# A change to a kernel

A Trainium2 kernel in Tile. Each change is traced through the code before it is run; then its result is given, and at the end why.

## The inputs

From the reference program:

~~~python
D_MODEL = 1024
BATCH = 1
SEQ = 2048
DEPTH = 1
CTX_LEN = 256
GRID_W = 64
D_MIX = D_MODEL
D_CONV = D_MIX // 4
CONV_K = 31
D_SSM = D_MIX // 2
SSM_HEAD_DIM = 64
SSM_HEADS = D_SSM // SSM_HEAD_DIM
SSM_GROUPS = 2
SSM_STATE = 128
SSM_CONV_K = 4
SSM_CHUNK = 64
D_XBC = D_SSM + 2 * SSM_GROUPS * SSM_STATE
D_POOL = D_MIX - D_CONV - D_SSM
POOL_WINDOWS = (2, 4, 8, 16)
POOL_GROUP = D_POOL // len(POOL_WINDOWS)
D_FF = 2816
FFN_K = 3
IN_SPLITS = (D_CONV, 2 * D_CONV, 2 * D_CONV + D_SSM, 2 * D_CONV + D_SSM + D_XBC, 2 * D_CONV + D_SSM + D_XBC + 2 * SSM_HEADS)
IN_COLS = IN_SPLITS[-1] + D_POOL
N_MOD = 6
DEEPNORM_ALPHA = (2.0 * DEPTH) ** 0.25
DEEPNORM_BETA = (8.0 * DEPTH) ** -0.25
LN_EPS = 1e-5
RMS_EPS = 1e-5
DT_MIN = 1e-3
DT_MAX = 1e-1
kernel_name = 'hybrid_conv_ssd_pool_dit_block'
F32 = jnp.float32
~~~

The reference program's inputs, by name, type and shape:

~~~text
x: float32 [1, 2048, 1024]
c: float32 [1, 1024]
ctx: float32 [1, 256, 1024]
c_ctx: float32 [1024]
w_mod: float32 [1, 1024, 6144]
b_mod: float32 [1, 6144]
w_in: float32 [1, 1024, 2320]
conv_dw_w: float32 [1, 31, 256]
conv_dw_b: float32 [1, 256]
conv_ln_g: float32 [1, 256]
conv_ln_b: float32 [1, 256]
conv_pw_w: float32 [1, 256, 256]
conv_pw_b: float32 [1, 256]
ssm_conv_w: float32 [1, 2, 4, 1024]
ssm_conv_b: float32 [1, 2, 1024]
ssm_dt_bias: float32 [1, 2, 8]
ssm_A_log: float32 [1, 2, 8]
ssm_D: float32 [1, 2, 8]
ssm_norm_g: float32 [1, 512]
pool_w: float32 [1, 4, 64, 64]
pool_scale: float32 [1, 256]
w_out: float32 [1, 1024, 1024]
ln1_g: float32 [1, 1024]
ln1_b: float32 [1, 1024]
w_up: float32 [1, 1024, 5632]
ffn_dw_w: float32 [1, 3, 3, 2816]
ffn_dw_b: float32 [1, 2816]
w_down: float32 [1, 2816, 1024]
ln2_g: float32 [1, 1024]
ln2_b: float32 [1, 1024]
~~~

## The kernel

This version passes the check below. Parts that the changes do not touch are left out, as marked.

~~~python
from contextlib import ExitStack
import concourse.bass as bass
import concourse.tile as tile
from concourse import mybir
from concourse.masks import make_identity
F32 = mybir.dt.float32
F32R = mybir.dt.float32r
AL = mybir.AluOpType
AF = mybir.ActivationFunctionType
PSUM = bass.MemoryType.PSUM
P = 128
SEQ = 2048
CTX = 256
D = 1024
KD = D // P
DSSM = 512
DFF = 2816
NF = DFF // P
CH = 512
NCH = SEQ // CH
NSUB = CH // P
HEADS = 8
TAPS = 31
ALPHA = 2.0 ** 0.25
LN_EPS = 1e-5
RMS_EPS = 1e-5
GW = 64
SB = 2
CUT = 704
YB = 3
LAG = TAPS // 2
COLS = [
# ... lines 33 to 36 left out
COFF = {}
# ... lines 38 to 41 left out
NCOL = _o
class Kern:
    def __init__(self, tc, t, scratch):
        self.tc, self.nc, self.t, self.s = tc, tc.nc, t, scratch
    def run(self):
        tc, t = self.tc, self.t
        with ExitStack() as es:
            self.cp = es.enter_context(tc.tile_pool(name="cp", bufs=1))
            self.wp = es.enter_context(tc.tile_pool(name="wp", bufs=2))
            self.lp = es.enter_context(tc.tile_pool(name="lp", bufs=2))
            ea, eb = ExitStack(), ExitStack()
            self.banks(ea, (("mm", 3), ("cc", 1), ("si", 1), ("so", 2), ("lo", 1)))
            self.consts()
            self.cbs = ExitStack()
            e1, e2, e3, e4, e5 = (ExitStack() for _ in range(5))
            self.sp = e1.enter_context(tc.tile_pool(name="sp", bufs=2, side="right"))
            self.ssd_consts()
            self.pc = e5.enter_context(tc.tile_pool(name="pc", bufs=2, side="right"))
            self.mod_first()
            self.p1 = e4.enter_context(tc.tile_pool(name="p1", bufs=2))
            e7 = ExitStack()
            self.ph = e7.enter_context(tc.tile_pool(name="ph", bufs=12))
            self.sd = [self.p1, self.p1]
            tail, side = self.sweep1()
            e5.close()
            e7.close()
            self.p2 = e2.enter_context(self.right("p2"))
            self.ngr = self.row(self.p2, t["norm_row"], "ngr")
            cat = [None] * 8
            with self.right("ss") as self.sd[1]:
                for _ in self.merge(tail, self.bwd(NCH - 1, cat, NSUB), side):
                    pass
            e4.close()
            ea.close()
            self.banks(eb, (("mm", 3), ("cv", 2), ("si", 1), ("so", 1), ("lo", 1)))
            self.p3 = e3.enter_context(tc.tile_pool(name="p3", bufs=2, reuse_waits="tile"))
            for _ in self.mix(NCH - 1, cat):
                pass
            self.ffn_pre()
            hs = self.ffn_h2(NCH - 1)
            for c in reversed(range(1, NCH)):
                side = self.back(c - 1)
                for f, _ in enumerate(self.ffn_up(c, hs)):
                    next(side, None)
                    if c == NCH - 1 or f % 2:
                        next(side, None)
                for _ in side:
                    pass
                hs = self.ffn_h2(c - 1)
            e2.close()
            e1.close()
            self.pd = es.enter_context(tc.tile_pool(name="pd", bufs=1, side="right", reuse_waits="tile"))
            wd = []
            for f, _ in enumerate(self.ffn_up(0, hs)):
                if f % 2:
                    wd.append(self.down_w(0, f // 2))
            e3.close()
            eb.close()
            self.dn = es.enter_context(tc.tile_pool(name="dn", bufs=8, space=PSUM, reuse_waits="tile"))
            self.p4 = es.enter_context(tc.tile_pool(name="p4", bufs=2, reuse_waits="tile"))
            self.ffn_rows()
            self.ffn_down(wd)
    def right(self, name):
        return self.tc.tile_pool(name=name, bufs=2, side="right", reuse_waits="tile")
    def merge(self, *gens):
        gens = list(gens)
        while gens:
            for g in list(gens):
                if next(g, gens) is gens:
                    gens.remove(g)
            yield
    def banks(self, es, what):
        for n, b in what:
            setattr(self, n, es.enter_context(self.tc.tile_pool(name=n, bufs=b, space=PSUM, reuse_waits="tile")))
    def bank(self, pool, name):
        return pool.tile([P, 512], F32, tag="b", name=name)
    def col(self, n, i):
        return self.cols[:, COFF[n] + i : COFF[n] + i + 1]
    def split(self, src, hi, lo):
        nc = self.nc
        nc.scalar.activation(hi, src, AF.Copy)
        nc.gpsimd.tensor_tensor(lo, src, hi.bitcast(F32), AL.subtract)
    def load_w(self, src, name):
        w = self.wp.tile([P, 1024], F32, tag="wraw", name=f"wr_{name}")
        hi = self.wp.tile([P, 1024], F32R, tag="whi", name=f"wh_{name}", bufs=3)
        lo = self.wp.tile([P, 1024], F32R, tag="wlo", name=f"wl_{name}", bufs=3)
        self.nc.sync.dma_start(w.rearrange("p (k t) -> p k t", k=2) if len(src.shape) == 3 else w, src)
        self.split(w, hi, lo)
        return hi, lo
    def mm3(self, out, a, b, first, last):
        nc = self.nc
        nc.tensor.matmul(out, a[0], b[0], start=first, stop=False)
        nc.tensor.matmul(out, a[0], b[1], start=False, stop=False)
        nc.tensor.matmul(out, a[1], b[0], start=False, stop=last)
    def rstd(self, out, var, pool, n, name, scale=1.0, eps=LN_EPS, np_=P):
        nc = self.nc
        v = pool.tile([P, n], F32, tag=f"rv{n}", name=f"rv_{name}")[:np_]
        nc.vector.tensor_scalar(v, var, scale, eps, AL.mult, AL.add)
        r = pool.tile([P, n], F32, tag=f"rr{n}", name=f"rr_{name}")[:np_]
        nc.gpsimd.tensor_tensor(r, v, self.mhalf[:np_, 0:1].to_broadcast([np_, n]), AL.pow)
        q = pool.tile([P, n], F32, tag=f"rq{n}", name=f"rq_{name}")[:np_]
        nc.vector.tensor_tensor(q, r, r, AL.mult)
        nc.vector.tensor_tensor(q, q, v, AL.mult)
        nc.vector.tensor_scalar(q, q, -0.5, 1.5, AL.mult, AL.add)
        nc.vector.tensor_tensor(out, r, q, AL.mult)
    def consts(self):
        nc, cp, t = self.nc, self.cp, self.t
        self.cols = cp.tile([P, NCOL], F32, name="cols")
        nc.sync.dma_start(self.cols, t["cols"])
        self.ident = cp.tile([P, P], F32, name="ident")
        make_identity(nc, self.ident)
        self.mhalf = cp.tile([P, 1], F32, name="mhalf")
        nc.gpsimd.memset(self.mhalf, -0.5)
        self.modc = cp.tile([P, 16, 2], F32, name="modc")
        self.modc2 = cp.tile([P, 32], F32, name="modc2")
        self.h2s = cp.tile([P, 8], F32, name="h2s")
        self.h2b = cp.tile([P, 8], F32, name="h2b")
        self.s = dict(self.s)
    def ssd_consts(self):
        nc, sp, t = self.nc, self.sp, self.t
        one = dict(bufs=1)
        self.tri = sp.tile([P, 2, P], F32, name="tri", **one)
        self.ones = sp.tile([P, P], F32, name="ones", **one)
# ... lines 165 to 168 left out
        self.drow = sp.tile([P, 2, 8], F32, name="drow", **one)
        nc.sync.dma_start(self.drow, t["d_rows"].unsqueeze(0).to_broadcast([P, 2, 8]))
        self.dtb = sp.tile([P, 16], F32, name="dtb", **one)
        nc.sync.dma_start(self.dtb, t["dt_rows"][0:1, :].to_broadcast([P, 16]))
        self.Arow = sp.tile([P, 16], F32, name="Arow", **one)
# ... lines 174 to 176 left out
        self.acol = {}
        self.state = [None, None]
    def mod_first(self):
        nc, tc, cp, t = self.nc, self.tc, self.cp, self.t
        self.scol = cp.tile([P, 8, 2], F32, name="scol")
        nc.scalar.activation(self.scol.rearrange("p k m -> p (k m)"), self.cols[:, COFF["cs"] : COFF["cs"] + 16], AF.Silu)
        mc = self.modc.rearrange("p (g j) m -> p g j m", g=2)
        bm = self.cols[:, COFF["bmod"] : COFF["bmod"] + 16].rearrange("p (g j) -> p g j", g=2)
        with tc.tile_pool(name="pm", bufs=2) as pm:
            for q in range(2):
                js = slice(4 * q, 4 * q + 4)
                bank = self.bank(self.mm, f"mod{q}")
                acc = [pm.tile([P, 512], F32, tag=f"ma{m}", name=f"ma{q}_{m}", bufs=1) for m in range(2)]
                for k in range(KD):
                    w = pm.tile([P, 1024], F32, tag="wm", name=f"wm{q}_{k}", bufs=8)
                    nc.sync.dma_start(w, t["w_mod"][q, k])
                    nc.tensor.matmul(bank[0:2, :], self.scol[:, k, :], w[:, 512:1024], start=(k == 0), stop=(k == KD - 1))
                    for m in range(2):
                        sk = self.scol[:, k, m : m + 1]
                        if k == 0:
                            nc.vector.tensor_scalar(acc[m], w[:, 0:512], sk, 0.0, AL.mult, AL.add)
                        else:
                            nc.vector.scalar_tensor_tensor(acc[m], w[:, 0:512], sk, acc[m], AL.mult, AL.add)
                row = pm.tile([2, 512], F32, tag="mrow", name=f"mrow{q}")
                nc.scalar.activation(row, bank[0:2, :], AF.Copy)
                tp = self.bank(self.si, f"modT{q}")
                for j in range(4):
                    nc.tensor.transpose(tp[:, 2 * j : 2 * j + 2], row[:, j * P : (j + 1) * P], self.ident[0:2, 0:2])
                    for m in range(2):
                        o = 8 + 4 * j + 2 * m
                        nc.tensor.matmul(tp[:, o : o + 2], acc[m][:, j * P : (j + 1) * P], self.ones[:, 0:2], start=True, stop=True)
                bq = [bm[:, g, js].unsqueeze(2).to_broadcast([P, 4, 2]) for g in range(2)]
                nc.vector.tensor_tensor(mc[:, 0, js, :], tp[:, 8:24].rearrange("p (j m b) -> p j m b", m=2, b=2)[:, :, :, 0], bq[0], AL.add)
                nc.vector.scalar_tensor_tensor(mc[:, 1, js, :], tp[:, 0:8].rearrange("p (j m) -> p j m", m=2), 1.0, bq[1], AL.add, AL.add)
    def mod_half(self, q):
        nc, t, p1 = self.nc, self.t, self.p1
        acc = self.bank(self.lo, f"macp{q}")
        tot = self.p1.tile([P, 512], F32, tag="c31", name=f"macc{q}", bufs=3)
        for k in range(KD):
            w = self.p1.tile([P, 512], F32, tag="c31", name=f"wm2_{q}_{k}", bufs=3)
            nc.sync.dma_start(w, t["w_mod2"][q, k])
            sk = self.scol[:, k, 0:1]
            if k == 0:
                nc.vector.tensor_scalar(acc, w, sk, 0.0, AL.mult, AL.add)
            else:
                nc.vector.scalar_tensor_tensor(tot if k == KD - 1 else acc, w, sk, acc, AL.mult, AL.add)
        ps = self.bank(self.lo, f"modp{q}")
        for j in range(4):
            nc.tensor.matmul(ps[:, 2 * j : 2 * j + 2], tot[:, j * P : (j + 1) * P], self.ones[:, 0:2], start=True, stop=True)
        nc.vector.tensor_tensor(
            self.modc2[:, 4 * q : 4 * q + 4], ps[:, 0:8].rearrange("p (j m) -> p j m", m=2)[:, :, 0],
            self.cols[:, COFF["bmod"] + 16 + 4 * q : COFF["bmod"] + 20 + 4 * q], AL.add)
    def mod_finish(self):
        nc = self.nc
        s1 = self.modc2[:, 16:24]
        nc.vector.tensor_scalar(s1, s1, 1.0, 1.0, AL.mult, AL.add)
        g1 = self.cols[:, COFF["ln1_g"] : COFF["ln1_g"] + 8]
        b1 = self.cols[:, COFF["ln1_b"] : COFF["ln1_b"] + 8]
        nc.vector.tensor_tensor(self.h2s, s1, g1, AL.mult)
        nc.vector.tensor_tensor(self.h2b, s1, b1, AL.mult)
        nc.vector.tensor_tensor(self.h2b, self.h2b, self.modc2[:, 8:16], AL.add)
        self.g1a = self.cp.tile([P, 8], F32, name="g1a")
        nc.vector.tensor_scalar(self.g1a, self.modc2[:, 0:8], 1.0 / ALPHA, 0.0, AL.mult, AL.add)
        for r, o in ((1, 24),):
            tp = self.bank(self.mm, f"grT{r}")
            nc.tensor.transpose(tp[0:8, 0:P], self.modc2[:, o : o + 8], self.ident)
            gr = self.p1.tile([8, P], F32, tag="grow", name=f"grow{r}", bufs=1)
            nc.vector.tensor_copy(gr, tp[0:8, 0:P])
            nc.sync.dma_start(self.s[f"g{r + 1}"][0].rearrange("(a b) -> a b", b=P), gr)
    def make_h(self, src, n, m, name):
        nc, p1 = self.nc, self.p1
        hs = []
        for k in range(KD):
            x = self.pc.tile([P, 512], F32, tag="xr", name=f"x_{name}_{k}", bufs=3)
            nc.sync.dma_start(x[:, :n], src(k))
            hi = self.ph.tile([P, 512], F32R, tag="hhi", name=f"hhi_{name}_{k}", bufs=8)
            lo = self.ph.tile([P, 512], F32R, tag="hlo", name=f"hlo_{name}_{k}", bufs=8)
            nc.scalar.activation(x[:, :n], x[:, :n], AF.Identity, bias=self.modc[:, k, m : m + 1], scale=self.modc[:, 8 + k, m : m + 1])
            self.split(x[:, :n], hi[:, :n], lo[:, :n])
            hs.append((hi, lo))
        return hs
    def proj(self, w, hs, n, name, order=tuple(range(KD))):
        ps = self.bank(self.mm, f"ps_{name}")
        for k in order:
            a = [v[:, k * P : (k + 1) * P] for v in w]
            self.mm3(ps[:, :n], a, [v[:, :n] for v in hs[k]], k == order[0], k == order[-1])
        return ps
    def conv4(self, out, raw, lo, n, d, j, name):
        nc = self.nc
        acc = self.pc.tile([P, 515], F32, tag="cacc", name=f"ca_{name}", bufs=3)
        base = COFF["sc_w"] + (d * 8 + j) * 4
        for k in range(4):
            off = lo + (k if d == 0 else 3 - k)
            wk = self.cols[:, base + k : base + k + 1]
            if k == 0:
                nc.scalar.activation(acc[:, :n], raw[:, off : off + n], AF.Identity, bias=self.col("sc_b", d * 8 + j), scale=wk)
            else:
                nc.vector.scalar_tensor_tensor(acc[:, :n], raw[:, off : off + n], wk, acc[:, :n], AL.mult, AL.add)
        nc.scalar.activation(out, acc[:, :n], AF.Silu)
    def dt_path(self, hs, n, key, name):
        nc, sp = self.nc, self.sp
# ... lines 278 to 281 left out
        raw = self.p1.tile([40, 512], F32, tag="dtraw", name=f"dtr_{name}", bufs=1)
# ... lines 283 to 287 left out
        def tl(tag, cols=64, bufs=1):
            return (self.p1 if tag[2] == "_" else sp).tile([P, cols], F32, tag=tag, name=f"{tag}_{name}", bufs=bufs)
        x, e, q, s_, s2 = tl("dt_x"), tl("dt_e"), tl("dt_q"), tl("dt_s"), tl("dt_s2")
        V = nc.vector
# ... lines 292 to 312 left out
        def v4(v):
            return v.rearrange("p (d s h) -> p d s h", d=2, s=ns)
# ... lines 315 to 327 left out
        exf = sp.tile([P, 3, w], F32, tag=f"ex{key}", name=f"ex_{name}", bufs=1)
# ... lines 329 to 335 left out
        if key == "x":
            return None
        rows = self.p1.tile([32, 2, P], F32, tag="arows", name=f"ar_{name}", bufs=1)
        V.tensor_copy(rows[0:nh], cps[0:nh, 256:512].rearrange("p (d l) -> p d l", d=2))
        return rows
    def ssd_in(self, d, key, s, ui, off, want_y, name):
# ... lines 342 to 344 left out
        def hb(v):
            return v.unsqueeze(2).to_broadcast([P, 8, 64])
        def h3(v):
            return v.rearrange("p (h e) -> p h e", h=8)
        r = {}
        if want_y:
            E = self.sd[d].tile([P, 8, P], F32, tag="E", name=f"E_{name}", bufs=SB)
# ... lines 352 to 361 left out
        btm = self.sd[d].tile([P, 256], F32, tag="btm", name=f"btm_{name}", bufs=SB)
        nc.scalar.activation(btm, bps[:, 0:256], AF.Copy)
        if want_y:
            gtm = self.sd[d].tile([P, 2, P], F32, tag="gtm", name=f"gtm_{name}", bufs=2)
# ... lines 366 to 372 left out
        xde = self.sd[d].tile([P, 512], F32, tag="xde", name=f"xde_{name}", bufs=SB)
        nc.vector.tensor_tensor(h3(xde), h3(xps), hb(ex[:, 2, d, s, :]), AL.mult)
        if want_y:
            xdt = self.sd[d].tile([P, 512], F32, tag="xdt", name=f"xdt_{name}", bufs=SB)
            nc.vector.tensor_tensor(h3(xdt), h3(xps), hb(dt[:, d, s, :]), AL.mult)
            xD = self.sd[d].tile([P, 512], F32, tag="xD", name=f"xD_{name}", bufs=SB)
# ... lines 379 to 384 left out
    def ssd_out(self, d, key, s, r, name):
        nc, sp = self.nc, self.sp
        dt, cum, ex = self.acol[key]
        def hb(v):
            return v.unsqueeze(2).to_broadcast([P, 8, 64])
        def h3(v):
            return v.rearrange("p (h e) -> p h e", h=8)
# ... lines 392 to 395 left out
        new = (sp if d else self.p1).tile([P, 512], F32, tag=f"state{d}", name=f"state_{name}")
        if st is None:
            nc.vector.tensor_copy(new, sps)
        else:
# ... lines 400 to 402 left out
        if "E" not in r:
            return None
        yo = self.bank(self.so, f"yo_{name}")
        for g in range(2):
            nc.tensor.matmul(yo[:, g * 256 : (g + 1) * 256], r["C"][g], st[:, g * 256 : (g + 1) * 256], start=True, stop=True)
        y = self.sd[d].tile([P, 512], F32, tag="y", name=f"y_{name}", bufs=NSUB if d else 2)
# ... lines 409 to 415 left out
    def ctx_part(self):
        nc, t, p1 = self.nc, self.t, self.p1
        n = CTX
        hs = self.make_h(lambda k: t["ctxT"][k], n, 1, "ctx")
        uf = []
        for j in range(6):
            ps = self.proj(self.load_w(t["w_x"][j], f"cx{j}"), hs, n, f"cx{j}")
            raw = self.pc.tile([P, 518], F32, tag="raw", name=f"raw_cx{j}", bufs=3)
# ... lines 424 to 426 left out
            f = self.p1.tile([P, 512], F32, tag="uf", name=f"uf_cx{j}", bufs=8)
# ... lines 428 to 432 left out
            for d, s, o in ((0, i, i * P), (1, 1 - i, n + (1 - i) * P)):
                nm = f"c{d}_{i}"
                self.ssd_out(d, "x", s, self.ssd_in(d, "x", s, uf, o, False, nm), nm)
    def sweep1(self):
        nc, t, p1 = self.nc, self.t, self.p1
        wd = self.pc.tile([P, 512], F32, tag="xr", name="wd_raw", bufs=3)[:, 0:320].rearrange("p (k c) -> p k c", k=8)
        nc.sync.dma_start(wd, t["w_dt"])
        hi = p1.tile([P, 8, 40], F32R, name="wd_hi", bufs=1)
        lo = p1.tile([P, 8, 40], F32R, name="wd_lo", bufs=1)
        self.split(wd, hi, lo)
        self.wdt = (hi, lo)
        self.pw = self.sp.tile([P, 2, 256], F32, name="pw", bufs=1)
        nc.sync.dma_start(self.pw, t["conv_pw_w"].rearrange("(k p) c -> p k c", p=P))
        self.plw = self.sp.tile([P, 2, P], F32, name="plw", bufs=1)
        nc.sync.dma_start(self.plw, t["pool_w"])
        self.pedge = self.sp.tile([P, 2, 16], F32, name="pedge", bufs=1)
        nc.sync.dma_start(self.pedge, t["pool_edge"])
        self.ctx_part()
        self.hal = None
        zero = p1.tile([P, LAG], F32, name="zero", bufs=1)
        nc.gpsimd.memset(zero, 0.0)
        for q in range(4):
            for o in (0, LAG + SEQ):
                nc.sync.dma_start(self.s["br"][q, :, o : o + LAG], zero)
        side = self.mods()
        for c in range(NCH):
            side = self.chunk(c, side)
        return side
    def mods(self):
        for q in range(8):
            self.mod_half(q)
            yield
        self.mod_finish()
    def scan_fwd(self, c, uf):
        ins = {}
        def fwd(s):
            ins[s] = self.ssd_in(0, c, s, uf, s * P, True, f"f{c}_{s}")
        def out(s):
            y = self.ssd_out(0, c, s, ins[s], f"f{c}_{s}")
            self.nc.sync.dma_start(self.s[f"yf{c}"][s * P : (s + 1) * P, :], y)
        fwd(0)
        yield
        for s in range(NSUB):
            if s + 1 < NSUB:
                fwd(s + 1)
                yield
            out(s)
            yield
    def chunk(self, c, side):
        nc, t, p1 = self.nc, self.t, self.p1
        n = CH
        last = c == NCH - 1
        def tick():
            next(side, None)
        hs = self.make_h(lambda k: t["xT"][k, :, c * CH : (c + 1) * CH], n, 0, f"c{c}")
        rows = self.dt_path(hs, n, c, f"c{c}")
        for d in range(2):
            nc.sync.dma_start(self.s[f"arow{c}"][d].rearrange("s h l -> (s h) l"), rows[:, d, :])
        tick()
        for _ in self.glu(c, hs):
            tick()
        conv = self.branches(c if last else c - 1, p1, self.cc) if c else None
        if c:
            side = self.merge(side, conv, conv)
        for _ in self.ppool(c, hs):
            tick()
        for _ in self.zproj(c, hs):
            tick()
        if c and not last:
            for _ in side:
                pass
        hal = None if last else p1.tile([P, 8, 3], F32, tag="hal", name=f"hal{c}")
        uf = [None] * 8
        for j in (4, 5, 6, 7, 0, 1, 2, 3):
            ps = self.proj(self.load_w(t["w_x"][j], f"x{c}_{j}"), hs, n, f"x{c}_{j}")
            raw = self.pc.tile([P, 518], F32, tag="raw", name=f"raw{c}_{j}", bufs=3)
            if c == 0:
                nc.gpsimd.memset(raw[:, 0:3], 0.0)
            else:
                nc.gpsimd.tensor_copy(raw[:, 0:3], self.hal[:, j, :])
            nc.scalar.activation(raw[:, 3:515], ps, AF.Copy)
            if last:
                nc.gpsimd.memset(raw[:, 515:518], 0.0)
            else:
                nc.gpsimd.tensor_copy(hal[:, j, :], raw[:, 512:515])
            f = self.p1.tile([P, 512], F32, tag="uf", name=f"uf{c}_{j}", bufs=8)
            self.conv4(f, raw, 0, n, 0, j, f"f{c}_{j}")
            uf[j] = f
            b = self.pc.tile([P, 515], F32, tag="ubc", name=f"ub{c}_{j}", bufs=2)
            i0 = 3 if c == 0 else 0
            m = 515 - i0 if last else 512 - i0
            self.conv4(b[:, :m], raw, i0, m, 1, j, f"b{c}_{j}")
            t0 = c * CH - 3 + i0
            nc.sync.dma_start(self.s["ub"][j, :, t0 : t0 + m], b[:, :m])
            if c == 0:
                tick()
        self.hal = hal
        if c == 0:
            for _ in side:
                pass
        scan = self.scan_fwd(c, uf)
        return (scan, conv) if last else scan
    def glu(self, c, hs):
        nc, t, p1, n = self.nc, self.t, self.p1, CH
        gl = p1.tile([P, 2, CH], F32, tag="gl", name=f"gl{c}")
        for j in range(2):
            pg = self.proj(self.load_w(t["w_x"][10 + j], f"g{c}_{j}"), hs, n, f"g{c}_{j}")
            sg = p1.tile([P, 512], F32, tag="z", name=f"sg{c}_{j}")
            yield
            nc.scalar.activation(sg, pg, AF.Tanh, scale=0.5)
            nc.vector.tensor_scalar(sg, sg, 0.5, 0.5, AL.mult, AL.add)
            pv = self.proj(self.load_w(t["w_x"][8 + j], f"a{c}_{j}"), hs, n, f"a{c}_{j}")
            nc.vector.tensor_tensor(gl[:, j, :], pv, sg, AL.mult)
            nc.sync.dma_start(self.s["br"][j, :, LAG + c * CH : LAG + (c + 1) * CH], gl[:, j, :])
            yield
    def ppool(self, c, hs):
        nc, t, p1, n = self.nc, self.t, self.p1, CH
        pb = p1.tile([P, 2, CH], F32, tag="gl", name=f"pb{c}")
        for j in range(2):
            pp = self.proj(self.load_w(t["w_x"][12 + j], f"p{c}_{j}"), hs, n, f"p{c}_{j}")
            nc.scalar.activation(pb[:, j, :], pp, AF.Copy)
            nc.sync.dma_start(self.s["br"][2 + j, :, LAG + c * CH : LAG + (c + 1) * CH], pb[:, j, :])
            yield
    def zproj(self, c, hs):
        nc, t, p1, n = self.nc, self.t, self.p1, CH
        zt = []
        for j in range(4):
            pz = self.proj(self.load_w(t["w_x"][14 + j], f"z{c}_{j}"), hs, n, f"z{c}_{j}")
            z = p1.tile([P, 512], F32, tag="zt", name=f"zt{c}_{j}", bufs=4)
            nc.scalar.activation(z, pz, AF.Copy)
            zt.append(z)
            yield
        for i in range(4):
            tp = self.bank(self.lo, f"zT{c}_{i}")
            for j in range(4):
                nc.tensor.transpose(tp[:, j * P : (j + 1) * P], zt[j][:, i * P : (i + 1) * P], self.ident)
            z = p1.tile([P, 512], F32, tag="z", name=f"zs{c}_{i}", bufs=2)
            nc.scalar.activation(z, tp, AF.Silu)
            nc.sync.dma_start(self.s[f"zs{c}"][i * P : (i + 1) * P, :], z)
            yield
    def branches(self, c, cb, bank):
        nc = self.nc
        t0 = c * CH
        def win(q):
            b = cb.tile([P, 2, CH + 2 * LAG], F32, tag="win", name=f"win{c}_{q}", bufs=1)
            nc.sync.dma_start(b, self.s["br"][2 * q : 2 * q + 2, :, t0 : t0 + CH + 2 * LAG].rearrange("j p t -> p j t"))
            return b
        yield from self.conv_branch(c, cb, win(0), bank)
        b = win(1)
        for j in range(2):
            self.pool_branch(c, cb, b, j)
            yield
    def keep(self, cb, ps, c, q, **kw):
        y = cb.tile([P, 512], F32, tag="cvt", name=f"ya{c}_{q}")
        self.nc.scalar.activation(y, ps, **kw)
        self.nc.sync.dma_start(self.s[f"yac{c}"][q], y)
    def conv_branch(self, c, cb, gl, bank):
        nc = self.nc
        accs = []
        for j in range(2):
            w = [self.col("dw_w", j * TAPS + k) for k in range(TAPS)]
            out = cb.tile([P, CH], F32, tag="c31", name=f"c31_{c}_{j}", bufs=3)
            acc = self.bank(bank, f"c31p_{c}_{j}") if bank else out
            nc.scalar.activation(acc, gl[:, j, 0:CH], AF.Identity, bias=self.col("dw_b", j), scale=w[0])
            for k in range(1, TAPS):
                nc.vector.scalar_tensor_tensor(out if k == TAPS - 1 else acc, gl[:, j, k : k + CH], w[k], acc, AL.mult, AL.add)
                if k % 6 == 0:
                    yield
            accs.append(out)
        mv = self.lp.tile([P, 4, 2], F32, tag="cmv", name=f"cmv{c}")
        cv = []
        for q in (0, 2):
            tp = self.bank(self.lo, f"ct{c}_{q}")
            for s in range(2):
                for j in range(2):
                    o = s * 256 + j * P
                    nc.tensor.transpose(tp[:, o : o + P], accs[j][:, (q + s) * P : (q + s + 1) * P], self.ident)
            v = cb.tile([P, 512], F32, tag="cvt", name=f"ctv{c}_{q}")
            nc.scalar.activation(v, tp, AF.Copy)
            for s in range(2):
                x = v[:, s * 256 : (s + 1) * 256]
                cv.append(x)
                st = self.lp.tile([P, 6], F32, tag="cst", name=f"cst{c}_{q}_{s}")
                nc.vector.bn_stats(st, x)
                nc.vector.bn_aggr(mv[:, q + s, :], st)
        rs = self.lp.tile([P, 4], F32, tag="crs", name=f"crs{c}")
        self.rstd(rs, mv[:, :, 1], self.lp, 4, f"c{c}")
        for s in range(4):
            nc.vector.tensor_scalar(cv[s], cv[s], mv[:, s, 0:1], rs[:, s : s + 1], AL.subtract, AL.mult)
        yield
        for j in range(2):
            bt = self.bank(self.lo, f"cb{c}_{j}")
            for s in range(4):
                nc.tensor.transpose(bt[:, s * P : (s + 1) * P], cv[s][:, j * P : (j + 1) * P], self.ident)
            nc.scalar.activation(accs[j], bt, AF.Silu, bias=self.col("ln_b", j), scale=self.col("ln_g", j))
        yield
        for m in range(2):
            ps = self.bank(self.lo, f"pw{c}_{m}")
            for k in range(2):
                nc.tensor.matmul(ps, self.pw[:, k, m * P : (m + 1) * P], accs[k], start=(k == 0), stop=(k == 1))
            self.keep(cb, ps, c, m, func=AF.Identity, bias=self.col("pw_b", m), scale=1.0)
        yield
    def pool_branch(self, c, cb, pb, j):
        nc = self.nc
        G = nc.gpsimd
        n = CH
        b = pb[:, j, :]
        s2 = cb.tile([P, 544], F32, tag="ps2", name=f"ps2_{c}_{j}", bufs=1)
        s4 = cb.tile([P, 544], F32, tag="ps4", name=f"ps4_{c}_{j}", bufs=1)
        def dbl(dst, src, i0, m, sh, p0=0):
            G.tensor_tensor(dst[p0:, i0 : i0 + m], src[p0:, i0 : i0 + m], src[p0:, i0 + sh : i0 + sh + m], AL.add)
        if j == 0:
            dbl(s2, b, 13, n + 2, 1)
            dbl(s4, s2, 13, n, 2, 64)
            parts = [(0, s2, 14), (64, s4, 13)]
        else:
            dbl(s2, b, 7, n + 14, 1)
            dbl(s4, s2, 7, n + 12, 2)
            dbl(s2, s4, 7, n + 8, 4)
            dbl(s4, s2, 7, n, 8, 64)
            parts = [(0, s2, 11), (64, s4, 7)]
        r = cb.tile([P, CH], F32, tag="c31", name=f"pr{c}_{j}", bufs=3)
        for p0, sm, off in parts:
            pr = slice(p0, p0 + 64)
            if c == 0:
                nc.vector.tensor_tensor(sm[pr, off : off + 8], sm[pr, off : off + 8], self.pedge[pr, j, 0:8], AL.mult)
            if c == NCH - 1:
                e = off + n - 8
                nc.vector.tensor_tensor(sm[pr, e : e + 8], sm[pr, e : e + 8], self.pedge[pr, j, 8:16], AL.mult)
            nc.vector.scalar_tensor_tensor(r[pr, :], sm[pr, off : off + n], self.cols[pr, COFF["p_inv"] + j : COFF["p_inv"] + j + 1], b[pr, LAG : LAG + n], AL.mult, AL.subtract)
        ps = self.bank(self.lo, f"pl{c}_{j}")
        nc.tensor.matmul(ps, self.plw[:, j, :], r, start=True, stop=True)
        self.keep(cb, ps, c, 2 + j, func=AF.Copy, scale=self.col("p_scale", j))
    def row(self, pool, src, name):
        n = src.shape[-1]
        r = pool.tile([P, n], F32, name=name, bufs=1)
        self.nc.sync.dma_start(r, src.to_broadcast([P, n]))
        return r
    def back(self, c):
        cat = [None] * 8
        if c == NCH - 2:
            self.cb = self.cbs.enter_context(self.right("cb"))
            side = self.branches(c, self.cb, None)
        else:
            side = iter(())
        with self.right("ss") as self.sd[1]:
            yield from self.merge(self.bwd(c, cat, 0), side, side)
        self.cbs.close()
        yield from self.mix(c, cat)
    def yac(self, c, cat):
        nc = self.nc
        for j in (0, 1, 6, 7):
            yr = self.mx.tile([P, 512], F32, tag="yac", name=f"yac{c}_{j}")
            nc.sync.dma_start(yr, self.s[f"yac{c}"][j if j < 2 else j - 4])
            hi = self.mx.tile([P, 512], F32R, tag="yah", name=f"yah{c}_{j}", bufs=4)
            lo = self.mx.tile([P, 512], F32R, tag="yal", name=f"yal{c}_{j}", bufs=4)
            self.split(yr, hi, lo)
            cat[j] = (hi, lo)
    def bwd(self, c, cat, lag):
        nc, p2 = self.nc, self.p2
        ybh = p2.tile([P, 4, 512], F32R, tag="ybh", name=f"ybh{c}", bufs=1)
        ybl = p2.tile([P, 4, 512], F32R, tag="ybl", name=f"ybl{c}", bufs=1)
        for i in range(4):
            cat[2 + i] = (ybh[:, i, :], ybl[:, i, :])
        ins = {}
        def first(s):
            t0 = c * CH + s * P
            u = self.sd[1].tile([P, 8, P], F32, tag="ur", name=f"ubr{c}_{s}")
            nc.scalar.dma_start(u, self.s["ub"][:, :, t0 : t0 + P].rearrange("j p t -> p j t"))
            ins[s] = self.ssd_in(1, c, s, [u[:, j, :] for j in range(8)], 0, True, f"b{c}_{s}")
        def scan(s):
            ins[s] = self.ssd_out(1, c, s, ins[s], f"b{c}_{s}")
        def rest(s):
            nm = f"{c}_{s}"
            rs_ = slice(s * P, (s + 1) * P)
            yf = p2.tile([P, 512], F32, tag="yf", name=f"yfr{nm}", bufs=YB)
            nc.sync.dma_start(yf, self.s[f"yf{c}"][rs_, :])
            zs = p2.tile([P, 512], F32, tag="yf", name=f"zsr{nm}", bufs=YB)
            nc.sync.dma_start(zs, self.s[f"zs{c}"][rs_, :])
            nc.vector.tensor_tensor(yf, yf, ins[s], AL.add)
            nc.vector.tensor_tensor(yf, yf, zs, AL.mult)
            sq = p2.tile([P, 1], F32, tag="sq", name=f"sq{nm}")
            nc.scalar.activation(zs, yf, AF.Square, accum_out=sq)
            rs = p2.tile([P, 1], F32, tag="yrs", name=f"yrs{nm}")
            self.rstd(rs, sq, p2, 1, f"y{nm}", scale=1.0 / DSSM, eps=RMS_EPS)
            nc.vector.scalar_tensor_tensor(yf, yf, rs, self.ngr, AL.mult, AL.mult)
            tp = self.bank(self.lo, f"yt{nm}")
            for i in range(4):
                nc.tensor.transpose(tp[:, i * P : (i + 1) * P], yf[:, i * P : (i + 1) * P], self.ident)
            tp3 = tp.rearrange("p (i l) -> p i l", i=4)
            ts = slice(s * P, (s + 1) * P)
            nc.scalar.activation(ybh[:, :, ts], tp3, AF.Copy)
            nc.vector.tensor_tensor(ybl[:, :, ts], tp3, ybh[:, :, ts].bitcast(F32), AL.subtract)
        order = list(reversed(range(NSUB)))
        first(order[0])
        yield
        for n, s in enumerate(order):
            if n + 1 < NSUB:
                first(order[n + 1])
                yield
            scan(s)
            if not lag:
                rest(s)
            yield
        for s in order if lag else ():
            rest(s)
            yield
    def mix(self, c, cat):
        with self.right("mx") as self.mx:
            self.yac(c, cat)
            if c < NCH - 1:
                yield
                yield
            yield from self.mix_rows(c, cat)
    def mix_rows(self, c, cat):
        nc, t = self.nc, self.t
        cs = slice(c * CH, (c + 1) * CH)
        xs = self.mx.tile([P, 4, 1024], F32, tag="xt", name=f"xt{c}", bufs=1)
        def turn(f):
            tp = self.bank(self.lo, f"rT{c}_{f}")
            for i in range(4):
                nc.tensor.transpose(tp[:, i * P : (i + 1) * P], rt[f][:, i * P : (i + 1) * P], self.ident)
            nc.scalar.activation(xs[:, :, f * P : (f + 1) * P], tp.rearrange("p (i l) -> p i l", i=4), AF.Copy)
        rt = []
        for f in range(8):
            x = self.mx.tile([P, 512], F32, tag="rt", name=f"rt{c}_{f}", bufs=2)
            nc.sync.dma_start(x, t["xT"][f, :, cs])
            ps = self.proj(self.load_w(t["w_o"][f], f"o{c}_{f}"), cat, CH, f"o{c}_{f}", (0, 1, 6, 7, 2, 3, 4, 5))
            nc.vector.scalar_tensor_tensor(x, ps, self.g1a[:, f : f + 1], x, AL.mult, AL.add)
            rt.append(x)
            if f:
                turn(f - 1)
            yield
        turn(7)
        for i in range(4):
# ... lines 768 to 770 left out
            nc.sync.dma_start(self.s[f"x1n{c}"][i * P : (i + 1) * P, :], x)
        yield
        for f in range(8):
            tp = self.bank(self.lo, f"ht{c}_{f}")
            for i in range(4):
                nc.tensor.transpose(tp[:, i * P : (i + 1) * P], xs[:, i, f * P : (f + 1) * P], self.ident)
            h = self.lp.tile([P, 512], F32, tag="ctv", name=f"h2_{c}_{f}")
            nc.scalar.activation(h, tp, AF.Identity, bias=self.h2b[:, f : f + 1], scale=self.h2s[:, f : f + 1])
            nc.sync.dma_start(self.s[f"h2T{c}"][f], h)
            if f % 4 == 3:
                yield
    def ln_stat(self, x, pool, name, eps=LN_EPS):
        nc = self.nc
        st = pool.tile([P, 2, 6], F32, tag="lst", bufs=4, name=f"st_{name}")
        for h in range(2):
            nc.vector.bn_stats(st[:, h, :], x[:, h * 512 : (h + 1) * 512])
        mv = pool.tile([P, 2], F32, tag="lmv", bufs=4, name=f"mv_{name}")
        nc.vector.bn_aggr(mv, st)
        rs = pool.tile([P, 1], F32, tag="lrs", bufs=4, name=f"rs_{name}")
        self.rstd(rs, mv[:, 1:2], pool, 1, name, eps=eps)
        return mv, rs
    def ffn_pre(self):
        nc, p3 = self.nc, self.p3
        self.gbuf = []
        for i in range(3):
            g = p3.tile([P, 12, 66], F32, name=f"gbuf{i}", bufs=1)
            nc.gpsimd.memset(g, 0.0)
            self.gbuf.append(g)
        self.gi = 0
    def ffn_rows(self):
        nc, t, p4 = self.nc, self.t, self.p4
        self.g2r = self.row(p4, self.s["g2"], "g2r")
        self.agr = self.row(p4, t["ln_rows"][0:1, :], "agr")
        self.abr = self.row(p4, t["ln_rows"][1:2, :], "abr")
        for r in (self.agr, self.abr):
            nc.gpsimd.tensor_scalar(r, r, ALPHA, 0.0, AL.mult, AL.add)
        self.l2g = self.row(p4, t["ln_rows"][2:3, :], "l2g")
        self.l2b = self.row(p4, t["ln_rows"][3:4, :], "l2b")
    def ffn_h2(self, c):
        nc, p3 = self.nc, self.p3
        n = CH if c == NCH - 1 else CH + P
        hs = []
        for k in range(KD):
            h = p3.tile([P, CH + P], F32, tag="h2r", name=f"h2r{c}_{k}")
            nc.sync.dma_start(h[:, 0:CH], self.s[f"h2T{c}"][k])
            if n > CH:
                nc.sync.dma_start(h[:, CH:n], self.s[f"h2T{c + 1}"][k, :, 0:P])
            hi = p3.tile([P, CH + P], F32R, tag="h2h", name=f"h2h{c}_{k}", bufs=11)
            lo = p3.tile([P, CH + P], F32R, tag="h2l", name=f"h2l{c}_{k}", bufs=11)
            self.split(h[:, :n], hi[:, :n], lo[:, :n])
            hs.append((hi, lo))
        return hs
    def ffn_up(self, c, hs):
        nc, t, p3 = self.nc, self.t, self.p3
        n = CH if c == NCH - 1 else CH + P
        v0 = P if c else 0
        spans = [(v0, n - v0)] if c else [(0, n // 2), (n // 2, n // 2)]
        for f in range(NF):
            G = self.gbuf[self.gi % 3]
            self.gi += 1
            if c < NCH - 1:
                car = p3.tile([P, 3, GW], F32, tag="car", name=f"car{c}_{f}", bufs=3)
                nc.sync.dma_start(car, self.s[f"gc{c + 1}"][f])
            w = self.load_w(t["w_up"][f, 0], f"ug{c}_{f}")
            ps = self.bank(self.mm, f"ug{c}_{f}")
            for k in range(KD):
                self.mm3(ps, [v[:, k * P : (k + 1) * P] for v in w], [v[:, 0:CH] for v in hs[k]], k == 0, k == KD - 1)
            nc.scalar.activation(G[:, 1:9, 1:65], ps.rearrange("p (r w) -> p r w", w=GW), AF.Copy)
            if c < NCH - 1:
                nc.gpsimd.tensor_copy(G[:, 9:12, 1:65], car)
            if c:
                nc.sync.dma_start(self.s[f"gc{c}"][f], G[:, 1:4, 1:65])
            accf = p3.tile([P, CH + P], F32, tag="fg", name=f"fg{c}_{f}")
            wc = [self.col("f_w", f * 9 + i) for i in range(9)]
            for o, m in spans:
                r0, nr = 1 + o // GW, m // GW
                acc = self.bank(self.cv, f"fa{c}_{f}_{o}")[:, :m].rearrange("p (r w) -> p r w", w=GW)
                nc.scalar.activation(acc, G[:, r0 : r0 + nr, 1:65], AF.Identity, bias=self.col("f_b", f), scale=wc[4])
                for i in range(9):
                    if i != 4:
                        dr, dc = r0 - 1 + i // 3, i % 3
                        nc.vector.scalar_tensor_tensor(acc, G[:, dr : dr + nr, dc : dc + GW], wc[i], acc, AL.mult, AL.add)
                nc.scalar.activation(accf[:, o - v0 : o - v0 + m], acc.rearrange("p r w -> p (r w)"), AF.Gelu_apprx_tanh)
            w = self.load_w(t["w_up"][f, 1], f"uv{c}_{f}")
            g = p3.tile([P, CH + P], F32, tag="g", name=f"g{c}_{f}", bufs=3)
            for o, m in spans:
                ps = self.bank(self.mm, f"uv{c}_{f}_{o}")[:, :m]
                for k in range(KD):
                    self.mm3(ps, [v[:, k * P : (k + 1) * P] for v in w], [v[:, o : o + m] for v in hs[k]], k == 0, k == KD - 1)
                nc.vector.tensor_tensor(g[:, o - v0 : o - v0 + m], ps, accf[:, o - v0 : o - v0 + m], AL.mult)
            nc.sync.dma_start(self.s[f"gs{c}"][f, :, v0:CH], g[:, 0 : CH - v0])
            if n > CH:
                nc.sync.dma_start(self.s[f"gs{c + 1}"][f, :, 0:P], g[:, CH - v0 : n - v0])
            yield
    def down_w(self, hf, kp):
        nc = self.nc
        w = self.wp.tile([P, 1024], F32, tag="wraw", name=f"wr_d{hf}_{kp}")
        hi = self.pd.tile([P, 1024], F32R, tag="dh", name=f"dh{hf}_{kp}", bufs=NF // 2)
        lo = self.pd.tile([P, 1024], F32R, tag="dl", name=f"dl{hf}_{kp}", bufs=NF // 2)
        nc.sync.dma_start(w, self.t["w_dn"][hf, kp])
        self.split(w, hi, lo)
        return hi, lo
    def ffn_down(self, wd):
        nc, p4 = self.nc, self.p4
        part = {}
        for hf in range(2):
            hsl = slice(hf * 512, (hf + 1) * 512)
            for c in reversed(range(NCH)):
                end = hf == 1 and c == 0
                acc = [self.bank(self.dn, f"d{c}_{hf}_{i}") for i in range(4)]
                rs, late = [], []
                for kp in range(NF // 2):
                    if len(wd) <= kp:
                        wd.append(self.down_w(hf, kp))
                    g = self.load_w(self.s[f"gs{c}"][2 * kp : 2 * kp + 2].rearrange("k p t -> p k t"), f"g{c}_{hf}_{kp}")
                    for kk in range(2):
                        k = kp * 2 + kk
                        ks = slice(kk * 512, (kk + 1) * 512)
                        a, b = [v[:, ks] for v in g], [v[:, ks] for v in wd[kp]]
                        if end and k >= NF - 3:
                            late.append((k, a, b))
                            continue
                        for i in range(4):
                            self.mm3(acc[i], [v[:, i * P : (i + 1) * P] for v in a], b, k == 0, k == NF - 1)
                    if hf == 1 and kp == 4:
                        for i in range(4):
                            rs.append(self.res_row(c, i))
                if late:
                    with self.tc.manual_schedule(engines={mybir.EngineType.PE}):
                        for i in range(4):
                            for k, a, b in late:
                                self.mm3(acc[i], [v[:, i * P : (i + 1) * P] for v in a], b, False, k == NF - 1)
                for i in range(4):
                    if hf == 0:
                        m = part[c, i] = p4.tile([P, 512], F32, tag="part", name=f"fm{c}_{i}", bufs=16)
                        nc.vector.tensor_tensor(m, acc[i], self.g2r[:, hsl], AL.mult)
                    else:
                        r = rs[i]
                        nc.vector.tensor_tensor(r[:, 0:512], r[:, 0:512], part[c, i], AL.add)
                        m = p4.tile([P, 512], F32, tag="fm", name=f"fn{c}_{i}")
                        nc.vector.tensor_tensor(m, acc[i], self.g2r[:, hsl], AL.mult)
                        (nc.gpsimd if end else nc.vector).tensor_tensor(r[:, hsl], r[:, hsl], m, AL.add)
                if hf == 1:
# ... lines 914 to 916 left out
    def res_row(self, c, i):
        nc = self.nc
        r = self.p4.tile([P, 1024], F32, tag="r1", name=f"r1_{c}_{i}", bufs=4)
        nc.sync.dma_start(r, self.s[f"x1n{c}"][i * P : (i + 1) * P, :])
        nc.vector.tensor_tensor(r, r, self.agr, AL.mult)
        nc.vector.tensor_tensor(r, r, self.abr, AL.add)
        return r
    def finish_row(self, c, i, r):
# ... lines 925 to 930 left out
        else:
            nb = self.lp.tile([P, 1], F32, tag="lnb", name=f"nb{c}_{i}")
# ... lines 933 to 938 left out
SCRATCH = {
    "ub": (8, P, SEQ), "g1": (1, D), "g2": (1, D), "br": (4, P, SEQ + 2 * LAG),
}
for _c in range(NCH):
    SCRATCH.update({
        f"yf{_c}": (CH, DSSM), f"zs{_c}": (CH, DSSM), f"yac{_c}": (4, P, CH), f"h2T{_c}": (8, P, CH),
# ... lines 945 to 948 left out
    def a(n):
        return np.asarray(inp[n], dtype=np.float32) if np.asarray(inp[n]).dtype != np.float32 else np.asarray(inp[n])
    def colt(v):
        return v.reshape(-1, P).T
    def mt(w):
        return w.reshape(KD, P, -1, P).transpose(2, 1, 0, 3)
    def pairs(w):
        k = w.shape[0] // P
        return w.reshape(k // 2, 2, P, w.shape[1]).transpose(0, 2, 1, 3)
# ... lines 958 to 1017 left out
def build(arrays, debug=()):
    import concourse.bacc as bacc
    nc = bacc.Bacc("TRN2", target_bir_lowering=False, num_devices=1, dynamic_dma_scratch_size=1024)
    t = {k: nc.dram_tensor(f"in_{k}", v.shape, F32, kind="ExternalInput").ap() for k, v in arrays.items()}
    t["out"] = nc.dram_tensor("out_0", (SEQ, D), F32, kind="ExternalOutput").ap()
    with tile.TileContext(nc, schedule_with_timeline_sim=True) as tc:
        with tc.tile_pool(name="scr", bufs=1, space=bass.MemoryType.DRAM) as dp:
            s = {}
            for k, shape in SCRATCH.items():
                if k in debug:
                    s[k] = nc.dram_tensor(f"dbg_{k}", shape, F32, kind="ExternalOutput").ap()
                else:
                    s[k] = dp.tile(list(shape), F32, name=f"scr_{k}")
            Kern(tc, t, s).run()
    return nc
def kernel(**inputs):
    from concourse.bass_utils import run_bass_kernel_spmd
    arrays = layout(inputs)
    nc = build(arrays)
    r = run_bass_kernel_spmd(nc, [{f"in_{k}": v for k, v in arrays.items()}], core_ids=[0])
    return r.results[0]["out_0"].reshape(1, SEQ, D)
~~~

## The check

Each version is built for the chip and then run in the instruction-level simulator with its race detector on. The run must end, and the outputs must be finite and agree with the reference within bounds. A version can fail by a data race, a semaphore race, a deadlock, NaN or inf, wrong values, a read of memory that it has not written, or a refusal by the build. The simulator fills memory that was never written with NaN and refuses most reads of bytes that still belong to an earlier tile. Tile gives a tile its slot at its first write; tiles of one tag take their slots in the order in which the code first writes them, while other ready work may be reordered; a deadlock over slots is found when the kernel is built. The race detector takes semaphore waits and drains, with what follows from them, as order. Queue order serves between TensorE's matmuls and transposes, except in the row-tile case below; on another engine it does not order a compute instruction's write after an earlier compute instruction's read, whatever the distance. It also counts as data races, when nothing orders them, two engines on one PSUM bank and 32-partition quadrant, reads included; two matmuls from different row tiles of one tiling mode into one bank and quadrant; and two Pool instructions in which different Q7 cores both read or both write the same 16 partitions, the cores being counted from each operand's start partition. A wait on an engine's compute instruction covers its earlier compute instructions. Most reads of SBUF or PSUM bytes last written under another tensor's name are refused, padding included.

## Change 1, to the kernel above

~~~diff
--- before.py
+++ after.py
@@ -79,12 +79,17 @@
                 pass
             self.ffn_pre()
             hs = self.ffn_h2(NCH - 1)
+            cb = e2.enter_context(self.right("cb"))
+            convs = [self.branches(c, cb, None) for c in reversed(range(NCH - 1))]
             for c in reversed(range(1, NCH)):
-                side = self.back(c - 1)
+                side, at = self.back(c - 1), None
                 for f, _ in enumerate(self.ffn_up(c, hs)):
-                    next(side, None)
-                    if c == NCH - 1 or f % 2:
-                        next(side, None)
+                    for _ in range(2 if len(convs) == NCH - 1 else 1):
+                        if convs and next(convs[0], self) is self:
+                            convs.pop(0)
+                    for _ in range(2 if c == NCH - 1 or f % 2 else 1):
+                        if at != "mix" or len(convs) < c:
+                            at = next(side, None)
                 for _ in side:
                     pass
                 hs = self.ffn_h2(c - 1)
@@ -210,8 +215,8 @@
                 nc.vector.scalar_tensor_tensor(mc[:, 1, js, :], tp[:, 0:8].rearrange("p (j m) -> p j m", m=2), 1.0, bq[1], AL.add, AL.add)
     def mod_half(self, q):
         nc, t, p1 = self.nc, self.t, self.p1
-        acc = self.bank(self.lo, f"macp{q}")
-        tot = self.p1.tile([P, 512], F32, tag="c31", name=f"macc{q}", bufs=3)
+        acc = self.bank(self.cc, f"macp{q}")
+        tot = self.p1.tile([P, 512], F32, tag="cvt", name=f"macc{q}")
         for k in range(KD):
             w = self.p1.tile([P, 512], F32, tag="c31", name=f"wm2_{q}_{k}", bufs=3)
             nc.sync.dma_start(w, t["w_mod2"][q, k])
@@ -220,6 +225,9 @@
                 nc.vector.tensor_scalar(acc, w, sk, 0.0, AL.mult, AL.add)
             else:
                 nc.vector.scalar_tensor_tensor(tot if k == KD - 1 else acc, w, sk, acc, AL.mult, AL.add)
+        return tot
+    def mod_sum(self, q, tot):
+        nc = self.nc
         ps = self.bank(self.lo, f"modp{q}")
         for j in range(4):
             nc.tensor.matmul(ps[:, 2 * j : 2 * j + 2], tot[:, j * P : (j + 1) * P], self.ones[:, 0:2], start=True, stop=True)
@@ -459,9 +467,15 @@
             side = self.chunk(c, side)
         return side
     def mods(self):
+        late = None
         for q in range(8):
-            self.mod_half(q)
-            yield
+            acc = self.mod_half(q)
+            yield
+            if late:
+                self.mod_sum(*late)
+            late = (q, acc)
+        yield
+        self.mod_sum(*late)
         self.mod_finish()
     def scan_fwd(self, c, uf):
         ins = {}
@@ -491,8 +505,8 @@
         tick()
         for _ in self.glu(c, hs):
             tick()
-        conv = self.branches(c if last else c - 1, p1, self.cc) if c else None
-        if c:
+        conv = self.branches(c, p1, self.cc) if last else None
+        if last:
             side = self.merge(side, conv, conv)
         for _ in self.ppool(c, hs):
             tick()
@@ -524,8 +538,7 @@
             self.conv4(b[:, :m], raw, i0, m, 1, j, f"b{c}_{j}")
             t0 = c * CH - 3 + i0
             nc.sync.dma_start(self.s["ub"][j, :, t0 : t0 + m], b[:, :m])
-            if c == 0:
-                tick()
+            tick()
         self.hal = hal
         if c == 0:
             for _ in side:
@@ -596,9 +609,11 @@
             nc.scalar.activation(acc, gl[:, j, 0:CH], AF.Identity, bias=self.col("dw_b", j), scale=w[0])
             for k in range(1, TAPS):
                 nc.vector.scalar_tensor_tensor(out if k == TAPS - 1 else acc, gl[:, j, k : k + CH], w[k], acc, AL.mult, AL.add)
-                if k % 6 == 0:
+                if k % 4 == 0:
                     yield
             accs.append(out)
+            yield
+        yield
         mv = self.lp.tile([P, 4, 2], F32, tag="cmv", name=f"cmv{c}")
         cv = []
         for q in (0, 2):
@@ -619,6 +634,7 @@
         self.rstd(rs, mv[:, :, 1], self.lp, 4, f"c{c}")
         for s in range(4):
             nc.vector.tensor_scalar(cv[s], cv[s], mv[:, s, 0:1], rs[:, s : s + 1], AL.subtract, AL.mult)
+        yield
         yield
         for j in range(2):
             bt = self.bank(self.lo, f"cb{c}_{j}")
@@ -670,14 +686,9 @@
         return r
     def back(self, c):
         cat = [None] * 8
-        if c == NCH - 2:
-            self.cb = self.cbs.enter_context(self.right("cb"))
-            side = self.branches(c, self.cb, None)
-        else:
-            side = iter(())
         with self.right("ss") as self.sd[1]:
-            yield from self.merge(self.bwd(c, cat, 0), side, side)
-        self.cbs.close()
+            yield from self.bwd(c, cat, 0)
+        yield "mix"
         yield from self.mix(c, cat)
     def yac(self, c, cat):
         nc = self.nc
~~~

### Trace

1. Hunks in order.
   - `run`: pool `cb` (right side) now opens once in `e2`; `convs` holds branches for chunks 2, 1, 0; the loop advances them beside `back`, with a gate on `"mix"`.
   - `mod_half`: `acc` moves from bank `lo` to bank `cc`; `tot` moves from tag `c31` to tag `cvt` (2 slots); it returns `tot`.
   - `mod_sum`: new method with the old `lo` matmuls and the `modc2` write.
   - `mods`: sums run one step late.
   - `chunk`: `branches` runs only in the last chunk; `tick()` now follows every `uf` column block in all chunks.
   - `conv_branch`: yields at `k % 4`, plus three further yields.
   - `back`: its own `cb` and merge are removed; it yields `"mix"` between `bwd` and `mix`.

2. Does the late sum overrun the two `cvt` slots? q=0: half0 writes tot0, yield, nothing to sum. q=1: half1 writes tot1, yield, sum0 reads tot0. q=2: half2 writes tot2 into tot0's slot, whose reader sum0 was written earlier. The middle trip q=4 has tot3 pending and tot4 reusing tot2's slot, with sum2 already written after half3. After q=7 come a yield, sum7 and `mod_finish`. At most two are live, and each slot's reader comes earlier in the code.

3. Who else holds `cvt`, `c31` or `cc` in `p1` while `mods` runs? Chunk 0 ends with `if c == 0: for _ in side: pass`, so `mods` is finished there. Branches in `p1` start only under `if last`, chunk 3. The single `cc` bank is written by VectorE at k=0..6 and last read at k=7, which writes `tot`; the next q then takes it. VectorE may read and write fp32 PSUM, and only `acc` is a PSUM input there.

4. Is `modp` in `lo` safe with `zproj`? `mod_sum` allocates, fills with four `start=True` matmuls and reads inside one step. Each writes its own two columns, columns 0 to 7 are all written before the read, and nothing accumulates. By the Trainium skill's PSUM page `first_mm` clears bits, not data, so the earlier columns survive. The `zT` bank is also filled and read between yields, so the one slot is never held across a switch.

5. Last chunk: can the new ticks leave scan 2 unfinished when `uf` tiles are replaced? `scan_fwd` has 1+6+1 = 8 yields and ends at the ninth `next`. The first `tick` plus four from `glu` gives 5; `ppool` gives 2, `zproj` 8, total 15. The scan ends before the first new `uf` block, so its eight `uf` tiles have all their readers written. In chunks 1 and 2 the scan is drained beforehand and the new ticks do nothing.

6. Count of `branches`: k = 4..28 gives 7, plus 1 after the append, times two = 16; then 1, 2, 1, 1 = 21; the pool part adds 2, so 23 yields, ended by the 24th `next`. In the last chunk the merge advances it twice per tick: 20 before the `uf` loop, and 4 more in that loop. Is `win(1)` read before `ppool(3)` writes `br`? It comes after 21 yields, while only four advances happen during `ppool`. `glu(3)` writes rows 0 and 1 before the generator starts. The exhausted duplicate is removed twice from the `merge` list, as its snapshot loop permits.

7. Do the longer gaps inside `conv_branch` break `cvt` or `c31`? The two `ctv` tiles stay live over two yields; only this generator uses `cvt` then, and `keep` comes after the transposes that read them. `c31`: out0, out1, then r0 in the third slot, and r1 in out0's slot after the `pw` matmuls. `mv` and `rs` are consumed before the yield. In `cb` the three generators run one after another, so they never overlap.

8. Does `mix(c-1)` read `yac{c-1}` only after it is written? `back` reaches `"mix"` at its ninth `next` (`bwd` has 8 yields).
   - c=3: two conv advances per f, so f=11 gives the 24th and pops conv 2. `back` stops at `"mix"` at f=4; `len(convs) < 3` opens at f=11, the pop coming first in the iteration. f=12..21 give conv 1 ten advances.
   - c=2: one per f; the 24th falls at f=13. `"mix"` is reached near f=5 and opens at f=13. f=14..21 give conv 0 eight.
   - c=1: 16 more, so the pop is at f=15, where `len(convs) < 1` holds.
   
   The unconditional drain `for _ in side` follows f=21, when the needed conv is done in each trip. All precede `e2.close()`.

9. Do moved branches read valid bytes? `br` is complete after `sweep1`: chunk 0 reads the zero halo at columns 0..14 and chunk 2 reads up to column 1565, written by chunk 3. `win` is loaded over all 542 columns. `pw`, `plw` and `pedge` are in `sp`, closed at `e1.close()` later; `cols` and `ident` are in `cp`. `bank` is `None`, so `acc` is `out` in SBUF, first written in full by the activation.

10. PSUM in the second bank set: `lo` has one slot. `conv_branch`, `rest`, `turn` and the `ht` loop each fill and evacuate it between yields. `ssd_in` is partly left out. Conv 1 now also runs beside `mix(2)`, whose shown `lo` uses are closed in the same way.

11. Pool-engine neighbours: `dbl` at `p0=64` shifts the Q7 mapping. Its full-width predecessor writes the tensor it reads, a true dependency for which Tile emits a wait. The next full write of `s4` is a new tile, released through the VectorE reader.

12. Pool stacking: right side is `sp`, `p2`, `cb`, then `ss` or `mx` alternately, each closed before the next opens; `e2` pops `cb`, then `p2`. The old peak had `cb` with `ss` and `p3`. New is `cb` with `mx`. In bytes, shown `ss`: 8192 E, 2048 btm, 2048 gtm, 3×4096, 8192 y, 8192 ur = 40960. Shown `mx`: 4096+8192+8192+16384+4096 = 40960. They are equal, so the printed tiles add no peak; three lines of `mix_rows` are left out, and any statistics tiles there would be a few hundred bytes.

13. Weighing: no shown line yields a fault. The riskiest new access is the `yac{c}` read in `mix` against branches that are now paced separately; `if at != "mix" or len(convs) < c` with the counts 11, 13 and 15 closes it. What remains is a small doubt about space in the `mx` plus `cb` overlap. The forecast is that the version passes.

Verdict before the run: it passes the check (chance of passing: 85 in 100).

### Result

The version passed the check.

## Why change 1 passed

A near version produced NaN or inf:

~~~text
NonfiniteError: scr_yac2_79 has 65536 nan elements, 100%
~~~

From that version to this one:

~~~diff
--- before.py
+++ after.py
@@ -83,12 +83,12 @@
             convs = [self.branches(c, cb, None) for c in reversed(range(NCH - 1))]
             for c in reversed(range(1, NCH)):
-                side = self.back(c - 1)
+                side, at = self.back(c - 1), None
                 for f, _ in enumerate(self.ffn_up(c, hs)):
-                    next(side, None)
-                    if c == NCH - 1 or f % 2:
-                        next(side, None)
                     for _ in range(2 if len(convs) == NCH - 1 else 1):
                         if convs and next(convs[0], self) is self:
                             convs.pop(0)
+                    for _ in range(2 if c == NCH - 1 or f % 2 else 1):
+                        if at != "mix" or len(convs) < c:
+                            at = next(side, None)
                 for _ in side:
                     pass
@@ -217,5 +217,5 @@
         nc, t, p1 = self.nc, self.t, self.p1
         acc = self.bank(self.cc, f"macp{q}")
-        tot = self.p1.tile([P, 512], F32, tag="c31", name=f"macc{q}", bufs=3)
+        tot = self.p1.tile([P, 512], F32, tag="cvt", name=f"macc{q}")
         for k in range(KD):
             w = self.p1.tile([P, 512], F32, tag="c31", name=f"wm2_{q}_{k}", bufs=3)
@@ -689,4 +689,5 @@
         with self.right("ss") as self.sd[1]:
             yield from self.bwd(c, cat, 0)
+        yield "mix"
         yield from self.mix(c, cat)
     def yac(self, c, cat):
~~~

The riskiest place is `mix(2)` loading `yac2`, because `branches(2)` now advances separately from `back(2)`. `bwd` with lag 0 yields 8 times, and at c = 3 `back` advances twice per f. Its ninth `next` therefore falls at f = 4. `branches` yields 23 times and issues its stores in the 21st to 23rd `next`, so at two per f the first store falls at f = 10.

In the near version the ninth `next` ran straight into `yac(2)`. Its loads thus preceded the stores in the code, and Tile's waits follow code order, so nothing made the load wait. The message, `scr_yac2_79 has 65536 nan elements, 100%`, fits: 65536 is 128 × 512, one q plane of `yac2` never written before the load.

Here `yield "mix"` takes the ninth `next`, and `if at != "mix" or len(convs) < c` holds the generator there. Conv 2 is popped at f = 11, conv 1 at f = 13 of c = 2 and conv 0 at f = 15 of c = 1. All come before f = 21 and the ungated drain. The conv advance also comes first in each iteration.

The deciding rule, from the check's text and the message, is that the simulator fills memory that was never written with NaN, and here the load of DRAM scratch read it. The load must follow the store in the code. The near version got through the build with `tot` on `c31`, so its message does not concern that line.

The trace in hindsight. The forecast was right. Step 8 decided it, and its counts hold on recount: `"mix"` at f = 4 and f = 5, pops at f = 11, 13 and 15, with 8 `bwd` yields and 23 in `branches`. Step 12 rested partly on a guess about the left-out lines of `mix_rows`, and its `ss` total could not include tiles in left-out `ssd_in` and `ssd_out` lines; step 10 likewise did not see all of `ssd_in`. The result settles these for the check: the space fits and the `lo` uses do not conflict. The chip itself was not run.

To carry over. When a change lets a producer and a consumer of one DRAM scratch tensor advance as separate Python generators, count the `next` calls of both, and confirm that the consumer's load is held until the producer's stores have been issued.
